# A change to a kernel

A Trainium2 kernel in raw Bass. Each change is traced through the code before it is run; then its result is given, and at the end why.

## The inputs

From the reference program:

~~~python
D_MODEL = 2048
BATCH = 1
SEQ = 256
DEPTH = 1
SG_GROUPS = 8
SG_GROUP_DIM = 128
SG_WIDTH = SG_GROUPS * SG_GROUP_DIM
SG_CHUNK = 128
N_HEADS = 8
N_KV_HEADS = 2
HEAD_DIM = 128
Q_PER_KV = N_HEADS // N_KV_HEADS
Q_WIDTH = N_HEADS * HEAD_DIM
KV_WIDTH = N_KV_HEADS * HEAD_DIM
WINDOW = 128
BLOCK = 128
ROPE_THETA = 500000.0
ROT_DIM = HEAD_DIM // 4
N_BRANCHES = 2
D_FF = 5632
CONV_WIDTH = 3
EPS = 1e-6
MASK_VALUE = -1e30
IN_WIDTH = 2 * SG_WIDTH + Q_WIDTH + 2 * KV_WIDTH + N_BRANCHES * D_MODEL
kernel_name = "hybrid_sgmlp_swa_sink_convffn_block"
_drawn_inputs = setup_inputs
def setup_inputs(seed: int = 0) -> dict:
    key = jax.random.key(seed)
    ks = jax.random.split(key, 20)
    f32 = jnp.float32
    def nrm(k, shape, scale):
        return jax.random.normal(k, shape, f32) * scale
    def gain(k, n):
        return 1.0 + 0.05 * jax.random.normal(k, (DEPTH, n), f32)
    return {
        "x": nrm(ks[0], (BATCH, SEQ, D_MODEL), 1.0),
        "norm_mix_pre": gain(ks[1], D_MODEL),
        "w_in": nrm(ks[2], (DEPTH, D_MODEL, IN_WIDTH), D_MODEL ** -0.5),
        "sg_ln_g": gain(ks[3], SG_WIDTH),
        "sg_ln_b": nrm(ks[4], (DEPTH, SG_WIDTH), 0.02),
        "sg_w": nrm(ks[5], (DEPTH, SG_GROUPS, SG_CHUNK, SG_CHUNK), SG_CHUNK ** -0.5),
        "sg_b": 1.0 + nrm(ks[6], (DEPTH, SG_GROUPS, SG_CHUNK), 0.05),
        "attn_sink": nrm(ks[7], (DEPTH, N_HEADS), 1.0),
        "w_branch_a": nrm(ks[8], (DEPTH, SG_WIDTH, D_MODEL), SG_WIDTH ** -0.5),
        "w_branch_b": nrm(ks[9], (DEPTH, Q_WIDTH, D_MODEL), Q_WIDTH ** -0.5),
        "w_out": nrm(ks[10], (DEPTH, D_MODEL, D_MODEL), D_MODEL ** -0.5),
        "norm_mix_post": gain(ks[11], D_MODEL),
        "norm_ffn_pre": gain(ks[12], D_MODEL),
        "w_up": nrm(ks[13], (DEPTH, D_MODEL, 2 * D_FF), D_MODEL ** -0.5),
        "conv_w": nrm(ks[14], (DEPTH, CONV_WIDTH, 2 * D_FF), CONV_WIDTH ** -0.5),
        "conv_b": nrm(ks[15], (DEPTH, 2 * D_FF), 0.01),
        "w_down": nrm(ks[16], (DEPTH, D_FF, D_MODEL), D_FF ** -0.5),
        "norm_ffn_post": gain(ks[17], D_MODEL),
    }
def setup_inputs(seed=0):
    import zlib
    import numpy as np
    out = dict(_drawn_inputs(seed))
    spreads = {}
    factors = {'sg_ln_b': 5.192, 'attn_sink': 42.656, 'conv_b': 6.996}
    for name, (base, spread) in spreads.items():
        noise = np.random.default_rng([zlib.crc32(name.encode()), seed]).standard_normal(out[name].shape)
        drawn = base * np.exp(spread * noise) if base else spread * noise
        out[name] = __import__('jax').numpy.asarray(drawn.astype(out[name].dtype))
    for name, factor in factors.items():
        out[name] = (out[name] * factor).astype(out[name].dtype)
    return out
~~~

## The kernel

This version passes the check below. Parts that the changes do not touch are left out, as marked.

~~~python
import concourse.bass as bass
from concourse import mybir
P = 128
D = 2048
SEQ = 256
NT = SEQ // P
KD = D // P
SGW = 1024
NG = SGW // P
NH = 8
NKV = 2
QPK = NH // NKV
DFF = 5632
KF = DFF // P
HALF = KF // 2
ROT = 32
ROPE_THETA = 500000.0
EPS = 1e-6
MASK_VALUE = -1e30
SCALE = float(P) ** -0.5
UNIT = 2048
RING = 4
BLK = 512
NB = D // BLK
T_V, T_KV, T_QU, T_MG, T_OUT, T_FFN = 0, 2, 3, 7, 19, 23
UP_TURNS = KF * 2 // 2 // RING
DOWN_UNITS = HALF // 2
DOWN_TURNS = -(-DOWN_UNITS // RING)
HALF_TURNS = UP_TURNS + 2 * DOWN_TURNS
T_END = T_FFN + 2 * HALF_TURNS
N_UNITS = 224
DOWN_STARTS = [T_FFN + UP_TURNS + h * HALF_TURNS + n * DOWN_TURNS for h in range(2) for n in range(2)]
SHORT_TURNS = [t + DOWN_TURNS - 1 for t in DOWN_STARTS]
def skipped(turn):
    return sum(t < turn for t in SHORT_TURNS)
def exists(turn, slot):
    return turn < T_END and not (slot == RING - 1 and turn in SHORT_TURNS)
def counts_for(turn, slot):
    return 1 if exists(turn, slot + 1) or slot == RING - 1 else 2
def build(nc, x, weights, gains, sg_gb, sg_wT, sg_b, sink, conv, ident_in, mask_in, rope_in, out):
    F32, F32R = mybir.dt.float32, mybir.dt.float32r
    ALU, ACT, AX = mybir.AluOpType, mybir.ActivationFunctionType, mybir.AxisListType
    KB = 1024
    base = 1152
    at = {}
    def region(name, size):
        at[name] = region.top
        region.top += size
    region.top = base
    region("w_hi", RING * 8 * KB)
    region("w_lo", RING * 8 * KB)
    region("raw", RING * 8 * KB)
    region("hT", 32 * KB)
    region("A", 32 * KB)
    region("B", 44 * KB)
    region("gain", 8 * KB)
    region("tmp", 8 * KB)
    region("misc", 2 * KB + 256)
    def sb(name, where, off, shape, dt=F32):
        return nc.alloc_sbuf_tensor_at(name, shape, dt, offset=at[where] + off)
    w_hi = [sb(f"w_hi{s}", "w_hi", s * 8 * KB, [P, UNIT], F32R) for s in range(RING)]
    w_lo = [sb(f"w_lo{s}", "w_lo", s * 8 * KB, [P, UNIT], F32R) for s in range(RING)]
    raw = [sb(f"raw{s}", "raw", s * 8 * KB, [P, UNIT]) for s in range(RING)]
    hT_hi = sb("hT_hi", "hT", 0, [P, KD, SEQ], F32R)
    hT_lo = sb("hT_lo", "hT", 16 * KB, [P, KD, SEQ], F32R)
    xn = sb("xn", "A", 0, [P, NT, D])
    x_tok = sb("x_tok", "A", 16 * KB, [P, NT, D])
    aT_hi = sb("aT_hi", "A", 0, [P, NG, SEQ], F32R)
    aT_lo = sb("aT_lo", "A", 8 * KB, [P, NG, SEQ], F32R)
    bT_hi = sb("bT_hi", "A", 16 * KB, [P, NH, SEQ], F32R)
    bT_lo = sb("bT_lo", "A", 24 * KB, [P, NH, SEQ], F32R)
    o_tok = sb("o_tok", "A", 0, [P, NT, D])
    f_tok = sb("f_tok", "A", 0, [P, NT, D])
    vg = sb("vg", "B", 0, [P, NT, SGW])
    uT = sb("uT", "B", 8 * KB, [P, NG, SEQ])
    vzT = sb("vzT", "B", 16 * KB, [P, NG, SEQ])
    ln_g = sb("ln_g", "B", 24 * KB, [P, SGW])
    ln_b = sb("ln_b", "B", 28 * KB, [P, SGW])
    sgb = sb("sgb", "B", 32 * KB, [P, NG, P])
    sgw = sb("sgw", "B", 36 * KB, [P, NG, P])
    v_tok = sb("v_tok", "B", 40 * KB, [P, NT, NKV * P])
    kT = sb("kT", "B", 42 * KB, [P, NKV, SEQ])
    mT_hi = sb("mT_hi", "B", 0, [P, KD, SEQ], F32R)
    mT_lo = sb("mT_lo", "B", 16 * KB, [P, KD, SEQ], F32R)
    g_ffn = sb("g_ffn", "B", 32 * KB, [P, D])
    act_hi = sb("act_hi", "B", 0, [P, HALF, SEQ], F32R)
    act_lo = sb("act_lo", "B", 22 * KB, [P, HALF, SEQ], F32R)
    gain = sb("gain", "gain", 0, [P, D])
    prob = [sb(f"prob{i}", "tmp", i * 2 * KB, [P, NT, SEQ]) for i in range(2)]
    pT = sb("pT", "tmp", 4 * KB, [P, NT, SEQ])
    qT = [sb(f"qT{i}", "tmp", (6 + i) * KB, [P, SEQ]) for i in range(2)]
    sig = [[sb(f"sig{p}{i}", "tmp", (2 * p + i) * KB, [P, SEQ]) for i in range(2)] for p in range(2)]
    squares = sb("squares", "tmp", 0, [P, BLK])
    diag = [sb(f"diag{t}", "tmp", 4 * KB + 512 * t, [P, P]) for t in range(NT)]
    conv_o = [[sb(f"conv_o{p}{i}", "tmp", (2 * p + i) * KB, [P, SEQ]) for i in range(2)] for p in range(2)]
    gelu_o = [sb(f"gelu_o{p}", "tmp", (4 + p) * KB, [P, SEQ]) for p in range(2)]
    prod = [sb(f"prod{p}", "tmp", (6 + p) * KB, [P, SEQ]) for p in range(2)]
    ident = sb("ident", "misc", 0, [P, P])
    convw = sb("convw", "misc", 512, [P, KF, 2, 4])
    small = sb("small", "misc", 512 + 1408, [P, 64])
    mask = sb("mask", "gain", 0, [P, NT, SEQ])
    ropes = sb("ropes", "gain", 2 * KB, [ROT, 2, SEQ])
    rot = sb("rot", "gain", 4 * KB, [ROT, SEQ])
    ssq, msq, rstd = small[:, 0:2], small[:, 2:4], small[:, 4:6]
    ssq4 = small[:, 6:14]
    neg_half = small[:, 14:15]
    mean_var = [small[:, 16 + 2 * t:18 + 2 * t] for t in range(NT)]
    stats = [small[:, 20 + 12 * t:32 + 12 * t] for t in range(NT)]
    gain_row = sb("gain_row", "tmp", 0, [1, D])
    ones_row = sb("ones_row", "gain", 5 * KB, [1, P])
    smax, negm, psum_p, esink = (small[:, 44 + 2 * i:46 + 2 * i] for i in range(4))
    den, rden = small[:, 52:54], small[:, 54:56]
    sinks = small[:, 56:64]
    def one(tensor, n):
        return tensor[:, bass.ds(n, 1), :].rearrange("p o s -> p (o s)")
    bank = [nc.alloc_psum_tensor(f"bank{i}", [P, BLK], F32) for i in range(8)]
    def sem(name):
        return nc.alloc_semaphore(name)
    raw_ready = [sem(f"raw_ready{s}") for s in range(RING)]
    wh_ready, wl_ready, w_used = sem("wh_ready"), sem("wl_ready"), sem("w_used")
# ... lines 121 to 123 left out
    post_in, ffn_gain_in, x_again, last_gain_in = sem("post_in"), sem("ffn_gain_in"), sem("x_again"), sem("last_gain_in")
# ... lines 125 to 129 left out
    vt_done = sem("vt_done")
    rope_copied, rope_turned, rope_sin, rope_cos, rope_done = (
        sem(n) for n in ("rope_copied", "rope_turned", "rope_sin", "rope_cos", "rope_done"))
    u_copied, vz_ready, vz_done = sem("u_copied"), sem("vz_ready"), sem("vz_done")
    sc_ready, sc_read, mx_done, nm_done, exp_done = (
        sem(n) for n in ("sc_ready", "sc_read", "mx_done", "nm_done", "exp_done"))
    den_done, rden_done, p_ready = sem("den_done"), sem("rden_done"), sem("p_ready")
    pt_ready, pt_free, pv_ready, bh_done, bl_free = (
        sem(n) for n in ("pt_ready", "pt_free", "pv_ready", "bh_done", "bl_free"))
    ug_done, a_done, ah_done, al_done = sem("ug_done"), sem("a_done"), sem("ah_done"), sem("al_done")
    sig_done, gated, m_done, mh_done, ml_done = (
        sem(n) for n in ("sig_done", "gated", "m_done", "mh_done", "ml_done"))
    o_ready, o_copied, o_sq = sem("o_ready"), sem("o_copied"), sem("o_sq")
    x1_done, x1_sq, xg_pool, xg_dve, diag_done = (
        sem(n) for n in ("x1_done", "x1_sq", "xg_pool", "xg_dve", "diag_done"))
    c_mid, c_left, c_done, ge_done, pr_done, acth_done, act_done = (
        sem(n) for n in ("c_mid", "c_left", "c_done", "ge_done", "pr_done", "acth_done", "act_done"))
    f_ready, f_done, f_sq, fg_pool, fg_dve, y_done = (
        sem(n) for n in ("f_ready", "f_done", "f_sq", "fg_pool", "fg_dve", "y_done"))
    stored = sem("stored")
    N_PRE, N_V, N_POST, N_FFN, N_LAST = [0, 1], [2, 3], [4, 6], [5, 7], [8, 9]
    V_Q = RING * T_QU
    START_FREE = RING
    def down_bank(h, n):
        return 4 * (1 - h) if n == 0 else 4 * h
    def load_unit(sp, T0, j, r=0):
        turn, slot = T0 + j // RING, j % RING
        if not exists(turn, slot):
            return
        if turn > 0:
            sp.wait_ge(wl_ready, (turn + r) * RING + slot - RING + 1)
        sp.dma_start(raw[slot][:, :], weights[(turn + r) * RING + slot - skipped(turn)]).then_inc(raw_ready[slot], 16)
    def round_unit(act, T0, j, r=0):
        turn, slot = T0 + j // RING, j % RING
        if not exists(turn, slot):
            return
        v = (turn + r) * RING + slot
        act.wait_ge(raw_ready[slot], (turn + r + 1 - (skipped(turn) if slot == RING - 1 else 0)) * 16)
        if turn > 0:
            act.wait_ge(w_used, v - RING + 1)
        act.activation(w_hi[slot][:, :], raw[slot][:, :], ACT.Copy).then_inc(wh_ready, counts_for(turn, slot))
    def rest_unit(dve, T0, j, r=0):
        turn, slot = T0 + j // RING, j % RING
        if not exists(turn, slot):
            return
        dve.wait_ge(wh_ready, (turn + r) * RING + slot + 1)
        count = 2 if (turn, slot) == (0, 3) else counts_for(turn, slot)
        dve.tensor_tensor(w_lo[slot][:, :], raw[slot][:, :], w_hi[slot][:, :], ALU.subtract).then_inc(wl_ready, count)
    block = nc.Block()
    with block:
        @block.sync
        def _(sp):
            half = D // 2
            sp.dma_start(gain_row[:, :], gains[0:1, :]).then_inc(gain_in, 16)
            for c in range(2):
                sp.dma_start(x_tok[:, 0, c * half:(c + 1) * half], x[0][:, c * half:(c + 1) * half]).then_inc(x_in[0][c], 16)
# ... lines 186 to 190 left out
            load_unit(sp, 0, 3)
            sp.dma_start(ln_g[:, :], sg_gb[0:1, :].partition_broadcast(P)).then_inc(sg_in, 16)
            sp.dma_start(ln_b[:, :], sg_gb[1:2, :].partition_broadcast(P)).then_inc(sg_in, 16)
            sp.dma_start(sgb[:, :, :], sg_b.partition_broadcast(P)).then_inc(sg_in, 16)
            sp.dma_start(sgw[:, :, :], sg_wT).then_inc(sg_in, 16)
            sp.dma_start(sinks, sink.partition_broadcast(P)).then_inc(sg_in, 16)
            sp.dma_start(convw[:, :, :, :], conv).then_inc(sg_in, 16)
            for j in range(RING):
# ... lines 199 to 207 left out
            sp.wait_ge(rope_done, NKV + NH)
            sp.dma_start(gain[:, :], gains[1:2, :].partition_broadcast(P)).then_inc(post_in, 16)
            with sp.Fori(0, T_OUT + 2 - (T_MG + 4)) as i:
                for j in range(RING):
                    load_unit(sp, T_MG + 4, j, i)
            sp.wait_ge(w_used, RING * T_OUT)
            for t in range(NT):
                sp.dma_start(x_tok[:, t, :], x[t]).then_inc(x_again, 16)
            sp.dma_start(g_ffn[:, :], gains[2:3, :].partition_broadcast(P)).then_inc(ffn_gain_in, 16)
            with sp.Fori(0, T_FFN - (T_OUT + 2)) as i:
                for j in range(RING):
                    load_unit(sp, T_OUT + 2, j, i)
            for h in range(2):
                T0 = T_FFN + h * HALF_TURNS
                with sp.Fori(0, UP_TURNS) as i:
                    for j in range(RING):
                        load_unit(sp, T0, j, i)
                if h == 0:
                    sp.wait_ge(o_copied, NB * NT)
                    sp.dma_start(gain[:, :], gains[3:4, :].partition_broadcast(P)).then_inc(last_gain_in, 16)
                for n in range(2):
                    for j in range(DOWN_TURNS * RING):
                        load_unit(sp, T0 + UP_TURNS + n * DOWN_TURNS, j)
            for t in range(NT):
                for b in range(NB):
                    col = slice(b * BLK, (b + 1) * BLK)
                    sp.wait_ge(y_done, NB * t + b + 1)
                    sp.dma_start(out[t][:, col], f_tok[:, t, col]).then_inc(stored, 16)
            sp.wait_ge(stored, 16 * NT * NB)
        @block.gpsimd
        def _(pool):
            pool.memset(ones_row[:, :], 1.0).then_inc(ones_set, 1)
            pool.memset(neg_half, -0.5).then_inc(half_set, 1)
            pool.wait_ge(half_set, 1)
            def power(n, t):
                pool.wait_ge(ms_done, n[t] + 1)
                pool.tensor_tensor(rstd[:, t:t + 1], msq[:, t:t + 1], neg_half, ALU.pow).then_inc(rstd_done, 1)
            def rope(n, dst, ahead=0):
                c = n + 1 + ahead
                pool.wait_ge(rope_turned, c)
                pool.tensor_tensor(rot[:, :], rot[:, :], ropes[:, 1, :], ALU.mult).then_inc(rope_sin, 1)
                pool.tensor_tensor(dst, dst, ropes[:, 0, :], ALU.mult).then_inc(rope_cos, 1)
                pool.wait_ge(rope_sin, c)
                pool.wait_ge(rope_cos, c)
                pool.tensor_tensor(dst, dst, rot[:, :], ALU.add).then_inc(rope_done, 1)
            power(N_PRE, 0)
            power(N_PRE, 1)
            pool.wait_ge(wh_ready, 3)
            pool.tensor_tensor(w_lo[2][:, :], raw[2][:, :], w_hi[2][:, :], ALU.subtract).then_inc(pool_lo, 1)
            pool.wait_ge(sg_in, 16 * 6)
            for t in range(NT):
# ... lines 259 to 261 left out
                pool.wait_ge(vmul_done, t + 1)
                pool.tensor_tensor(vg[:, t, :], vg[:, t, :], ln_b[:, :], ALU.add).then_inc(vn_done, 1)
            pool.wait_ge(tables_in, 32)
            for g in range(NKV):
# ... lines 266 to 270 left out
            for t in range(NT):
# ... lines 272 to 276 left out
                power(N_FFN, t)
            pool.wait_ge(last_gain_in, 16)
            for t in range(NT):
                for b in range(2):
                    col = slice(b * BLK, (b + 1) * BLK)
                    pool.wait_ge(f_sq, 2 * t + b + 1)
                    pool.tensor_tensor(f_tok[:, t, col], f_tok[:, t, col], gain[:, col], ALU.mult).then_inc(fg_pool, 1)
            for t in range(NT):
                power(N_LAST, t)
        @block.scalar
        def _(act):
            def square(t, b, src, junk, size, done):
                act.activation(junk, src[:, t, b * size:(b + 1) * size], ACT.Square,
                               accum_out=ssq4[:, NB * t + b:NB * t + b + 1]).then_inc(done, 1)
            def turn_hi(first_bank, n, t, blocks=range(NB)):
                for b in blocks:
                    act.wait_ge(tr_done, n + NB * t + b + 1)
                    act.activation(hT_hi[:, 4 * b:4 * b + 4, t * P:(t + 1) * P],
                                   bank[first_bank + b][:, :].rearrange("p (k s) -> p k s", k=4),
                                   ACT.Copy).then_inc(hh_done, 1)
            def rope_copy(v, b, dst, n):
                act.wait_ge(w_used, v + 1)
                act.activation(dst, bank[b][:, 0:SEQ], ACT.Copy).then_inc(rope_copied, 1)
            def exps(h, p):
                act.wait_ge(nm_done, h + 1)
                for t in range(NT):
                    act.activation(prob[p][:, t, :], prob[p][:, t, :], ACT.Exp, bias=negm[:, t:t + 1],
                                   accum_out=psum_p[:, t:t + 1]).then_inc(exp_done, 1)
                act.activation(esink, negm, ACT.Exp, bias=sinks[:, bass.ds(h, 1)]).then_inc(exp_done, 1)
            def b_hi(h):
                act.wait_ge(pv_ready, h + 1)
                act.activation(one(bT_hi, h), bank[6][:, 0:SEQ], ACT.Copy).then_inc(bh_done, 1)
# ... lines 309 to 355 left out
            def sigmoid(n, i, p, v, guard=True):
                act.wait_ge(w_used, v + 1)
                if guard:
                    act.wait_ge(ml_done, n - 1)
                act.activation(sig[p][i][:, :], bank[2 * p + i][:, 0:SEQ], ACT.Sigmoid).then_inc(sig_done, 1)
            def m_hi(n, p):
                act.wait_ge(m_done, n + 1)
                act.activation(one(mT_hi, n), sig[p][0][:, :], ACT.Copy).then_inc(mh_done, 1)
            def pair(T0, j0, r, n, first=False):
                v = (T0 + r) * RING + j0
                if first:
# ... lines 367 to 373 left out
                    act.wait_ge(a_done, 1)
                    act.activation(aT_hi[:, :, :], uT[:, :, :], ACT.Copy).then_inc(ah_done, 1)
                    b_hi(NH - 1)
                    act.wait_ge(pt_ready, NH)
# ... lines 378 to 393 left out
            for b in range(NB):
                round_unit(act, T_OUT + b, 3)
                for t in range(NT):
                    if t == 0:
                        act.wait_ge(o_ready, b + 1)
                    else:
                        if b < NB - 1:
                            round_unit(act, T_OUT + b, 4)
                            round_unit(act, T_OUT + b, 5)
                        act.wait_ge(w_used, RING * (T_OUT + b + 1))
                    if b + t > 0:
                        act.wait_ge(o_sq, 2 * b + t)
# ... lines 406 to 415 left out
                            if c > 0:
                                act.wait_ge(x1_sq, NB * t + c)
                            square(t, c, x_tok, squares[:, :], BLK, x1_sq)
                if b < NB - 1:
                    round_unit(act, T_OUT + b, 6)
            turn_hi(4, NB * NT, 0)
            turn_hi(0, NB * NT, 1)
            round_unit(act, T_OUT + NB - 1, 6)
            act.wait_ge(x1_sq, NB * NT)
            def up(T0, j0, r, pp, h):
                p = (j0 // 2) % 2
                v = (T0 + r) * RING + j0
                for i in range(2):
                    round_unit(act, T0, j0 + i + 3, r)
                    act.wait_ge(w_used, v + i + 1)
                    act.wait_ge(pr_done, pp + 1)
                    act.activation(conv_o[p][i][:, :], bank[4 * h + 2 * p + i][:, 0:SEQ], ACT.Identity,
                                   scale=convw[:, bass.ds(pp, 1), i, 1], bias=convw[:, bass.ds(pp, 1), i, 3]).then_inc(c_mid, 1)
                act.wait_ge(c_done, START_FREE + 2 * pp + 1)
                act.activation(gelu_o[p][:, :], conv_o[p][0][:, :], ACT.Gelu_apprx_tanh).then_inc(ge_done, 1)
                act.wait_ge(pr_done, pp + 1 + 2)
                act.activation(one(act_hi, pp - HALF * h), prod[p][:, :], ACT.Copy).then_inc(acth_done, 1)
            for h in range(2):
                T0 = T_FFN + h * HALF_TURNS
                with act.Fori(0, UP_TURNS) as i:
                    for q in range(2):
                        up(T0, 2 * q, i, 2 * i + q + HALF * h, h)
                for n in range(2):
                    for j in range(DOWN_TURNS * RING):
                        round_unit(act, T0 + UP_TURNS + n * DOWN_TURNS, j + 3)
            for n in range(2):
                for t in range(NT):
                    for c in range(2):
                        b = 2 * n + c
# ... lines 450 to 455 left out
        def _(dve):
            def mean_square(t):
                dve.tensor_scalar(msq[:, t:t + 1], ssq[:, t:t + 1], 1.0 / D, EPS, ALU.mult, ALU.add).then_inc(ms_done, 1)
            def mean_square_of(t, parts, count):
                dve.tensor_reduce(ssq[:, t:t + 1], ssq4[:, NB * t:NB * t + parts], AX.X, ALU.add).then_inc(red_done, 1)
                dve.wait_ge(red_done, count)
                mean_square(t)
            def turn_lo(first_bank, n, t, blocks=range(NB)):
                for b in blocks:
                    dst = (slice(None), slice(4 * b, 4 * b + 4), slice(t * P, (t + 1) * P))
                    dve.wait_ge(hh_done, n + NB * t + b + 1)
                    dve.tensor_tensor(hT_lo[dst], bank[first_bank + b][:, :].rearrange("p (k s) -> p k s", k=4),
                                      hT_hi[dst], ALU.subtract).then_inc(hl_done, 1)
            def turned(n, src):
                dve.wait_ge(rope_copied, n + 1)
                if not isinstance(n, int) or n > 0:
                    dve.wait_ge(rope_done, n)
                dve.stream_shuffle(rot[:, :], src, [(i + ROT // 2) % ROT for i in range(ROT)]).then_inc(rope_turned, 1)
            def scores(h, p, guard=True):
                dve.wait_ge(sc_ready, h + 1)
                if guard:
                    dve.wait_ge(pt_ready, h - 1)
                dve.scalar_tensor_tensor(prob[p][:, :, :], bank[4][:, :].rearrange("p (t s) -> p t s", t=NT), SCALE,
                                         mask[:, :, :], ALU.mult, ALU.add).then_inc(sc_read, 1)
                dve.wait_ge(sc_read, h + 1)
                dve.tensor_reduce(smax, prob[p][:, :, :], AX.X, ALU.max).then_inc(mx_done, 1)
                dve.wait_ge(mx_done, h + 1)
                dve.tensor_scalar(negm, smax, sinks[:, bass.ds(h, 1)], -1.0, ALU.max, ALU.mult).then_inc(nm_done, 1)
            def probabilities(h, p):
                dve.wait_ge(exp_done, 3 * h + 3)
                dve.tensor_tensor(den, psum_p, esink, ALU.add).then_inc(den_done, 1)
                dve.wait_ge(den_done, h + 1)
                dve.reciprocal(rden, den).then_inc(rden_done, 1)
                dve.wait_ge(rden_done, h + 1)
                for t in range(NT):
                    dve.tensor_scalar(prob[p][:, t, :], prob[p][:, t, :], rden[:, t:t + 1], None, ALU.mult).then_inc(p_ready, 1)
            def copy_pT(h, guard=True):
                dve.wait_ge(pt_ready, h + 1)
                if guard:
                    dve.wait_ge(pv_ready, h)
                dve.tensor_copy(pT[:, :, :], bank[5][:, :].rearrange("p (k s) -> p k s", k=NT)).then_inc(pt_free, 1)
            def vz(h):
                dve.wait_ge(vz_ready, h + 1)
                dve.tensor_tensor(vzT[:, bass.ds(h, 1), :].rearrange("p g (c t) -> p (g c) t", c=NT),
                                  bank[7][:, 0:SEQ].rearrange("p (c t) -> p c t", c=NT),
                                  sgb[:, bass.ds(h, 1), :].broadcast_to([P, NT, P]), ALU.add).then_inc(vz_done, 1)
            def b_lo(h):
                dve.wait_ge(bh_done, h + 1)
                dve.tensor_tensor(one(bT_lo, h), bank[6][:, 0:SEQ], one(bT_hi, h), ALU.subtract).then_inc(bl_free, 1)
# ... lines 505 to 517 left out
            def mixer_norm(t):
                dve.wait_ge(sq_done, 2 * t + 2)
                mean_square_of(t, 2, t + 1)
            def mixer_scale(t, b):
                col = slice(b * BLK, (b + 1) * BLK)
                dve.scalar_tensor_tensor(xn[:, t, col], x_tok[:, t, col], rstd[:, t:t + 1], bank[4 + b][:, :],
                                         ALU.mult, ALU.mult).then_inc(xn_done, 1)
# ... lines 525 to 566 left out
            def merged(n, p):
                for i in range(2):
                    dve.tensor_tensor(sig[p][i][:, :], sig[p][i][:, :], bank[4 + 2 * p + i][:, 0:SEQ], ALU.mult).then_inc(gated, 1)
                dve.wait_ge(gated, 2 * n + 2)
                dve.tensor_tensor(sig[p][0][:, :], sig[p][0][:, :], sig[p][1][:, :], ALU.add).then_inc(m_done, 1)
                dve.wait_ge(mh_done, n + 1)
                dve.tensor_tensor(one(mT_lo, n), sig[p][0][:, :], one(mT_hi, n), ALU.subtract).then_inc(ml_done, 1)
            def pair(T0, j0, r, n, first=False):
# ... lines 575 to 594 left out
                for p in range(2):
                    rest_unit(dve, T0, j0 + 7 + p, r)
                    dve.wait_ge(sig_done, 2 * (n + p) + 2)
                    dve.wait_ge(w_used, v + 4 + p + 1)
                    merged(n + p, p)
            pair(T_MG, 0, 0, 0, first=True)
# ... lines 601 to 604 left out
            def scaled(t, b):
                col = slice(b * BLK, (b + 1) * BLK)
                dve.wait_ge(x1_done, NB * t + b + 1)
                dve.tensor_tensor(o_tok[:, t, col], x_tok[:, t, col], g_ffn[:, col], ALU.mult).then_inc(xg_dve, 1)
            def residual(t):
                dve.wait_ge(x_again, 16 * NT)
                dve.wait_ge(rstd_done, N_POST[t] + 1)
                dve.wait_ge(o_copied, 2 * (NB - 1) + t + 1)
                for b in range(NB):
                    col = slice(b * BLK, (b + 1) * BLK)
                    dve.scalar_tensor_tensor(x_tok[:, t, col], o_tok[:, t, col], rstd[:, t:t + 1], x_tok[:, t, col],
                                             ALU.mult, ALU.add).then_inc(x1_done, 1)
                dve.wait_ge(ffn_gain_in, 16)
                scaled(t, 2)
# ... lines 619 to 626 left out
            def diagonal(t):
                dve.wait_ge(rstd_done, N_FFN[t] + 1)
                dve.tensor_scalar(diag[t][:, :], ident[:, :], rstd[:, t:t + 1], None, ALU.mult).then_inc(diag_done, 1)
            dve.wait_ge(post_in, 16)
            for b in range(NB):
                rest_unit(dve, T_OUT + b, 3)
                for t in range(NT):
                    if t == 1 and b < NB - 1:
                        rest_unit(dve, T_OUT + b, 4)
                        rest_unit(dve, T_OUT + b, 5)
                    dve.wait_ge(o_sq, 2 * b + t + 1)
                    if b == NB - 1:
                        mean_square_of(t, NB, NT + 2 * t + 1)
                    dve.tensor_tensor(o_tok[:, t, b * BLK:(b + 1) * BLK], bank[2 * (b % 2) + t][:, :],
                                      gain[:, b * BLK:(b + 1) * BLK], ALU.mult).then_inc(o_copied, 1)
                    if b == NB - 1:
                        if t == 1:
                            diagonal(0)
                        residual(t)
                if b < NB - 1:
                    rest_unit(dve, T_OUT + b, 6)
            diagonal(1)
            dve.sem_inc(c_done, START_FREE)
            dve.sem_inc(pr_done, 2)
            turn_lo(4, NB * NT, 0)
            turn_lo(0, NB * NT, 1)
            rest_unit(dve, T_OUT + NB - 1, 6)
            def up(T0, j0, r, pp, h):
                p = (j0 // 2) % 2
                for i in range(2):
                    c = conv_o[p][i]
                    src = bank[4 * h + 2 * p + i]
                    rest_unit(dve, T0, j0 + i + 3, r)
                    dve.wait_ge(c_mid, 2 * pp + i + 1)
                    dve.scalar_tensor_tensor(c[:, 1:SEQ], src[:, 0:SEQ - 1], convw[:, bass.ds(pp, 1), i, 0], c[:, 1:SEQ],
                                             ALU.mult, ALU.add).then_inc(c_left, 1)
                    dve.wait_ge(c_left, 2 * pp + i + 1)
                    dve.scalar_tensor_tensor(c[:, 0:SEQ - 1], src[:, 1:SEQ], convw[:, bass.ds(pp, 1), i, 2], c[:, 0:SEQ - 1],
                                             ALU.mult, ALU.add).then_inc(c_done, 1)
                dve.wait_ge(ge_done, pp + 1)
                dve.wait_ge(c_done, START_FREE + 2 * pp + 2)
                dve.tensor_tensor(prod[p][:, :], gelu_o[p][:, :], conv_o[p][1][:, :], ALU.mult).then_inc(pr_done, 1)
                dve.wait_ge(acth_done, pp + 1)
                dve.tensor_tensor(one(act_lo, pp - HALF * h), prod[p][:, :], one(act_hi, pp - HALF * h),
                                  ALU.subtract).then_inc(act_done, 1)
            def f_block(h, n, tiles=range(NT), blocks=range(2)):
                for t in tiles:
                    if (h, n) != (1, 1):
                        dve.wait_ge(w_used, RING * (T_FFN + h * HALF_TURNS + UP_TURNS + (n + 1) * DOWN_TURNS))
                    for c in blocks:
                        if (h, n) == (1, 1):
                            dve.wait_ge(f_ready, 2 * t + c + 1)
                        col = slice((2 * n + c) * BLK, (2 * n + c + 1) * BLK)
                        src = bank[down_bank(h, n) + 2 * t + c]
                        if h == 0:
                            dve.tensor_copy(f_tok[:, t, col], src[:, :]).then_inc(f_done, 1)
                        else:
                            dve.wait_ge(f_done, 4 * n + 2 * t + c + 1)
                            dve.tensor_tensor(f_tok[:, t, col], f_tok[:, t, col], src[:, :], ALU.add).then_inc(f_done, 1)
            for h in range(2):
                T0 = T_FFN + h * HALF_TURNS
# ... lines 688 to 695 left out
                if h == 0:
                    f_block(h, 1)
            dve.wait_ge(last_gain_in, 16)
            for t in range(NT):
                for c in range(2):
# ... lines 701 to 703 left out
                    if c == 1:
                        mean_square_of(t, NB, 3 * NT + t + 1)
                    dve.tensor_tensor(f_tok[:, t, col], f_tok[:, t, col], gain[:, col], ALU.mult).then_inc(fg_dve, 1)
                dve.wait_ge(rstd_done, N_LAST[t] + 1)
                dve.wait_ge(fg_pool, 2 * t + 2)
                dve.wait_ge(fg_dve, 2 * t + 2)
                for b in range(NB):
                    col = slice(b * BLK, (b + 1) * BLK)
                    dve.scalar_tensor_tensor(f_tok[:, t, col], f_tok[:, t, col], rstd[:, t:t + 1], x_tok[:, t, col],
                                             ALU.mult, ALU.add).then_inc(y_done, 1)
        @block.tensor
        def _(pe):
            def passes(dst, a_hi, a_lo, b_hi, b_lo, first, last):
                pe.matmul(dst, a_hi, b_hi, start=first, stop=False)
                pe.matmul(dst, a_hi, b_lo, start=False, stop=False)
                return pe.matmul(dst, a_lo, b_hi, start=False, stop=last)
            def arrived(T0, j, r=0):
                pe.wait_ge(wl_ready, (T0 + r) * RING + j + 1)
            def stationary(T0, j, r, dst, rhs_hi, rhs_lo, ks=range(KD), done=None, turned=0):
                hi = w_hi[j % RING][:, :].rearrange("p (k m) -> p k m", m=P)
                lo = w_lo[j % RING][:, :].rearrange("p (k m) -> p k m", m=P)
                for k in ks:
                    i = k - ks[0]
                    if turned and k % 4 == 0:
                        pe.wait_ge(hl_done, turned + k // 4 + 1)
                    last = passes(dst, hi[:, k, :], lo[:, k, :], rhs_hi[:, i, :], rhs_lo[:, i, :], i == 0, i == len(ks) - 1)
                if done is None:
                    last.then_inc(w_used, 1)
            def tokens(T0, banks, src_hi, src_lo, waits=None, ready=None, order=None):
                for t, c in order or [(t, c) for t in range(NT) for c in range(RING)]:
                    if t == 0:
                        arrived(T0, c)
                    if waits:
                        waits(t, c)
                    hi = w_hi[c][:, :].rearrange("p (k n) -> p k n", n=BLK)
                    lo = w_lo[c][:, :].rearrange("p (k n) -> p k n", n=BLK)
                    for kk in range(4):
                        k = 4 * c + kk
                        tt = slice(t * P, (t + 1) * P)
                        last = passes(banks[t][:, :], src_hi[:, k, tt], src_lo[:, k, tt], hi[:, kk, :], lo[:, kk, :],
                                      k == 0, k == KD - 1)
                    if t == NT - 1:
                        last.then_inc(w_used, 1)
                    elif ready is not None and c == RING - 1:
                        last.then_inc(ready, 1)
            def turn_block(src, first_bank, t, b, rhs):
                for k in range(4):
                    dst = bank[first_bank + b][:, k * P:(k + 1) * P]
                    part = src[:, t, (4 * b + k) * P:(4 * b + k + 1) * P]
                    if rhs is ident:
                        last = pe.transpose(dst, part, ident[:, :])
                    else:
                        last = pe.matmul(dst, part, rhs[:, :], start=True, stop=True)
                last.then_inc(tr_done, 1)
            def scores(h, p, guard=True):
                pe.wait_ge(rope_done, NKV + h + 1)
                if guard:
                    pe.wait_ge(sc_read, h)
                g = kv_of(h, p)
                for t in range(NT):
                    last = pe.matmul(bank[4][:, t * SEQ:(t + 1) * SEQ], qT[p][:, t * P:(t + 1) * P], g, start=True, stop=True)
                last.then_inc(sc_ready, 1)
            def kv_of(h, p):
                return kT[:, bass.ds(h // QPK, 1), :].rearrange("p g s -> p (g s)")
            def turn_probs(h, p):
                pe.wait_ge(p_ready, 2 * h + 2)
                pe.wait_ge(pt_free, h + 1)
                for t in range(NT):
                    for k in range(NT):
                        last = pe.transpose(bank[5][:, k * SEQ + t * P:k * SEQ + (t + 1) * P],
                                            prob[p][:, t, k * P:(k + 1) * P], ident[:, :])
                last.then_inc(pt_ready, 1)
            def values(h, g):
                pe.wait_ge(pt_free, h + 2)
                pe.wait_ge(bl_free, h + 1)
                for k in range(NT):
                    last = pe.matmul(bank[6][:, 0:SEQ], v_tok[:, k, g * P:(g + 1) * P], pT[:, k, :],
                                     start=k == 0, stop=k == NT - 1)
                last.then_inc(pv_ready, 1)
            def spatial(h, guard=True):
                if guard:
                    pe.wait_ge(vz_done, h)
                for c in range(NT):
                    last = pe.matmul(bank[7][:, c * P:(c + 1) * P], vg[:, c, h * P:(h + 1) * P], sgw[:, h, :],
                                     start=True, stop=True)
                last.then_inc(vz_ready, 1)
            def head(h, T0):
                p = h % 2
# ... lines 792 to 819 left out
            def v_waits(t, c):
                if (t, c) == (1, 0):
                    for b in range(NB):
                        pe.wait_ge(xn_done, NB + b + 1)
                        turn_block(xn, 4, 1, b, ident)
                pe.wait_ge(hl_done, NB * t + c + 1)
                if (t, c) == (0, 2):
                    pe.wait_ge(pool_lo, 1)
# ... lines 828 to 849 left out
            def branches(T0, j, r, p, guard):
                arrived(T0, j, r)
                if guard is not None:
                    pe.wait_ge(gated, guard)
                stationary(T0, j, r, bank[4 + 2 * p][:, 0:SEQ], aT_hi, aT_lo, ks=range(0, 8), done=False)
                stationary(T0, j, r, bank[5 + 2 * p][:, 0:SEQ], bT_hi, bT_lo, ks=range(8, 16))
# ... lines 856 to 883 left out
            for b in range(NB):
                def o_waits(t, c):
                    if b == 0 and t == 0:
                        if c == 0:
                            pe.wait_ge(sig_done, 2 * KD)
                        pe.wait_ge(ml_done, 4 * c + 4)
                    if b >= 2 and c == 0:
                        pe.wait_ge(o_copied, 2 * (b - 2) + t + 1)
                tokens(T_OUT + b, bank[2 * (b % 2):2 * (b % 2) + 2], mT_hi, mT_lo, waits=o_waits, ready=o_ready)
            for t in range(NT):
# ... lines 894 to 900 left out
            def down(T1, j, h, first_bank, tiles=range(NT), blocks=range(2)):
                slot = j % RING
                if 0 in tiles and 0 in blocks:
                    arrived(T1, j)
                    pe.wait_ge(act_done, HALF * h + 2 * j + 2)
                hi = w_hi[slot][:, :].rearrange("p (k c n) -> p k c n", k=2, c=2)
                lo = w_lo[slot][:, :].rearrange("p (k c n) -> p k c n", k=2, c=2)
                for kk in range(2):
                    k = 2 * j + kk
                    first, final = k == 0, k == HALF - 1
                    for t in tiles:
                        tt = slice(t * P, (t + 1) * P)
                        dst = [bank[first_bank + 2 * t + c][:, :] for c in range(2)]
                        for c in blocks:
                            pe.matmul(dst[c], act_hi[:, k, tt], hi[:, kk, c, :], start=first, stop=False)
                        for c in blocks:
                            pe.matmul(dst[c], act_hi[:, k, tt], lo[:, kk, c, :], start=False, stop=False)
                        for c in blocks:
                            last = pe.matmul(dst[c], act_lo[:, k, tt], hi[:, kk, c, :], start=False, stop=final)
                if len(tiles) == NT:
                    last.then_inc(w_used, counts_for(T1 + j // RING, slot))
                return last
            for h in range(2):
                T0 = T_FFN + h * HALF_TURNS
                if h == 1:
                    pe.wait_ge(f_done, 4)
                with pe.Fori(0, UP_TURNS) as i:
                    for j in range(RING):
                        arrived(T0, j, i)
                        pe.wait_ge(c_done, (i + UP_TURNS * h) * RING + j + 1)
                        stationary(T0, j, i, bank[4 * h + j][:, 0:SEQ], hT_hi, hT_lo,
                                   turned=NB * (2 * NT - 1) if (h, j) == (0, 0) else 0)
                for n in range(2):
                    T1 = T0 + UP_TURNS + n * DOWN_TURNS
                    first_bank = down_bank(h, n)
                    if n == 0 and h == 1:
                        pe.wait_ge(f_done, 8)
                    if n == 1:
                        pe.wait_ge(c_done, START_FREE + 2 * HALF * (h + 1))
                    split = DOWN_UNITS - RING if (h, n) == (1, 1) else DOWN_UNITS
                    for j in range(split):
                        down(T1, j, h, first_bank)
                    if split < DOWN_UNITS:
                        for t, blocks in ((0, [0, 1]), (1, [0]), (1, [1])):
                            for j in range(split, DOWN_UNITS):
                                last = down(T1, j, h, first_bank, [t], blocks)
                            last.then_inc(f_ready, len(blocks))
def _constants():
    import numpy as np
    ident = np.eye(P, dtype=np.float32)
    q = np.arange(P)[:, None, None] + P * np.arange(NT)[None, :, None]
    k = np.arange(SEQ)[None, None, :]
    mask = np.where(np.abs(k - q) <= P, 0.0, MASK_VALUE).astype(np.float32)
    pos = np.arange(SEQ, dtype=np.float32)
    inv = np.float32(ROPE_THETA) ** (-np.arange(0, ROT, 2, dtype=np.float32) / np.float32(ROT))
    ang = (pos[None, :] * inv[:, None]).astype(np.float32)
    cos, sin = np.cos(ang).astype(np.float32), np.sin(ang).astype(np.float32)
    rope = np.stack([np.concatenate([cos, cos]), np.concatenate([-sin, sin])], axis=1)
    return ident, mask, np.ascontiguousarray(rope)
def _pack(w_in, w_a, w_b, w_out, w_up, w_down):
    import numpy as np
    units = []
    def rows(w, k0, nk, c0, nc_):
        return w[k0 * P:(k0 + nk) * P, c0:c0 + nc_].reshape(nk, P, nc_).transpose(1, 0, 2)
    def add(*parts):
        units.append(np.concatenate([p.reshape(P, -1) for p in parts], axis=1))
    u0, v0, q0 = 0, SGW, 2 * SGW
# ... lines 968 to 997 left out
def kernel(x, norm_mix_pre, w_in, sg_ln_g, sg_ln_b, sg_w, sg_b, attn_sink, w_branch_a, w_branch_b, w_out,
# ... lines 999 to 1022 left out
    args = [nc.dram_tensor(k, v.shape, mybir.dt.from_np(v.dtype), kind="ExternalInput").ap() for k, v in arrays.items()]
    out = nc.dram_tensor("out", (NT, P, D), mybir.dt.float32, kind="ExternalOutput").ap()
# ... lines 1025 to 1028 left out
~~~

## The check

Each version is built for the chip and then run in the instruction-level simulator with its race detector on. The run must end, and the outputs must be finite and agree with the reference within bounds. A version can fail by a data race, a semaphore race, a deadlock, NaN or inf, wrong values, a read of memory that it has not written, or a refusal by the build. The simulator fills memory that was never written with NaN and refuses most reads of bytes that still belong to an earlier tile.

## Change 1, to the kernel above

~~~diff
--- before.py
+++ after.py
@@ -63,6 +63,7 @@
     raw = [sb(f"raw{s}", "raw", s * 8 * KB, [P, UNIT]) for s in range(RING)]
     hT_hi = sb("hT_hi", "hT", 0, [P, KD, SEQ], F32R)
     hT_lo = sb("hT_lo", "hT", 16 * KB, [P, KD, SEQ], F32R)
+    hT = sb("hT", "hT", 0, [P, 2, KD, SEQ], F32R)
     xn = sb("xn", "A", 0, [P, NT, D])
     x_tok = sb("x_tok", "A", 16 * KB, [P, NT, D])
     aT_hi = sb("aT_hi", "A", 0, [P, NG, SEQ], F32R)
@@ -95,6 +96,8 @@
     conv_o = [[sb(f"conv_o{p}{i}", "tmp", (2 * p + i) * KB, [P, SEQ]) for i in range(2)] for p in range(2)]
     gelu_o = [sb(f"gelu_o{p}", "tmp", (4 + p) * KB, [P, SEQ]) for p in range(2)]
     prod = [sb(f"prod{p}", "tmp", (6 + p) * KB, [P, SEQ]) for p in range(2)]
+    up_o = [[sb(f"up_o{p}{i}", "gain", (2 * p + i) * KB, [P, SEQ]) for i in range(2)] for p in range(2)]
+    up_lo = [[sb(f"up_lo{p}{i}", "gain", (4 + 2 * p + i) * KB, [P, SEQ]) for i in range(2)] for p in range(2)]
     ident = sb("ident", "misc", 0, [P, P])
     convw = sb("convw", "misc", 512, [P, KF, 2, 4])
     small = sb("small", "misc", 512 + 1408, [P, 64])
@@ -142,6 +145,7 @@
     o_ready, o_copied, o_sq = sem("o_ready"), sem("o_copied"), sem("o_sq")
     x1_done, x1_sq, xg_pool, xg_dve, diag_done = (
         sem(n) for n in ("x1_done", "x1_sq", "xg_pool", "xg_dve", "diag_done"))
+    lo_out, up_free = sem("lo_out"), sem("up_free")
     c_mid, c_left, c_done, ge_done, pr_done, acth_done, act_done = (
         sem(n) for n in ("c_mid", "c_left", "c_done", "ge_done", "pr_done", "acth_done", "act_done"))
     f_ready, f_done, f_sq, fg_pool, fg_dve, y_done = (
@@ -222,10 +226,10 @@
                 with sp.Fori(0, UP_TURNS) as i:
                     for j in range(RING):
                         load_unit(sp, T0, j, i)
-                if h == 0:
-                    sp.wait_ge(o_copied, NB * NT)
-                    sp.dma_start(gain[:, :], gains[3:4, :].partition_broadcast(P)).then_inc(last_gain_in, 16)
                 for n in range(2):
+                    if (h, n) == (1, 1):
+                        sp.wait_ge(c_done, 2 * KF)
+                        sp.dma_start(gain[:, :], gains[3:4, :].partition_broadcast(P)).then_inc(last_gain_in, 16)
                     for j in range(DOWN_TURNS * RING):
                         load_unit(sp, T0 + UP_TURNS + n * DOWN_TURNS, j)
             for t in range(NT):
@@ -428,10 +432,12 @@
                 for i in range(2):
                     round_unit(act, T0, j0 + i + 3, r)
                     act.wait_ge(w_used, v + i + 1)
+                    act.activation(up_lo[p][i][:, :], bank[4 * h + 2 * p + i][:, SEQ:2 * SEQ], ACT.Copy).then_inc(lo_out, 1)
+                    act.wait_ge(up_free, START_FREE + 2 * pp + i + 1)
                     act.wait_ge(pr_done, pp + 1)
-                    act.activation(conv_o[p][i][:, :], bank[4 * h + 2 * p + i][:, 0:SEQ], ACT.Identity,
+                    act.activation(conv_o[p][i][:, :], up_o[p][i][:, :], ACT.Identity,
                                    scale=convw[:, bass.ds(pp, 1), i, 1], bias=convw[:, bass.ds(pp, 1), i, 3]).then_inc(c_mid, 1)
-                act.wait_ge(c_done, START_FREE + 2 * pp + 1)
+                act.wait_ge(c_done, 2 * pp + 1)
                 act.activation(gelu_o[p][:, :], conv_o[p][0][:, :], ACT.Gelu_apprx_tanh).then_inc(ge_done, 1)
                 act.wait_ge(pr_done, pp + 1 + 2)
                 act.activation(one(act_hi, pp - HALF * h), prod[p][:, :], ACT.Copy).then_inc(acth_done, 1)
@@ -646,7 +652,7 @@
                 if b < NB - 1:
                     rest_unit(dve, T_OUT + b, 6)
             diagonal(1)
-            dve.sem_inc(c_done, START_FREE)
+            dve.sem_inc(up_free, START_FREE)
             dve.sem_inc(pr_done, 2)
             turn_lo(4, NB * NT, 0)
             turn_lo(0, NB * NT, 1)
@@ -655,7 +661,9 @@
                 p = (j0 // 2) % 2
                 for i in range(2):
                     c = conv_o[p][i]
-                    src = bank[4 * h + 2 * p + i]
+                    src = up_o[p][i]
+                    dve.wait_ge(lo_out, 2 * pp + i + 1)
+                    dve.tensor_tensor(src[:, :], bank[4 * h + 2 * p + i][:, 0:SEQ], up_lo[p][i][:, :], ALU.add).then_inc(up_free, 1)
                     rest_unit(dve, T0, j0 + i + 3, r)
                     dve.wait_ge(c_mid, 2 * pp + i + 1)
                     dve.scalar_tensor_tensor(c[:, 1:SEQ], src[:, 0:SEQ - 1], convw[:, bass.ds(pp, 1), i, 0], c[:, 1:SEQ],
@@ -664,7 +672,7 @@
                     dve.scalar_tensor_tensor(c[:, 0:SEQ - 1], src[:, 1:SEQ], convw[:, bass.ds(pp, 1), i, 2], c[:, 0:SEQ - 1],
                                              ALU.mult, ALU.add).then_inc(c_done, 1)
                 dve.wait_ge(ge_done, pp + 1)
-                dve.wait_ge(c_done, START_FREE + 2 * pp + 2)
+                dve.wait_ge(c_done, 2 * pp + 2)
                 dve.tensor_tensor(prod[p][:, :], gelu_o[p][:, :], conv_o[p][1][:, :], ALU.mult).then_inc(pr_done, 1)
                 dve.wait_ge(acth_done, pp + 1)
                 dve.tensor_tensor(one(act_lo, pp - HALF * h), prod[p][:, :], one(act_hi, pp - HALF * h),
@@ -719,16 +727,24 @@
                 return pe.matmul(dst, a_lo, b_hi, start=False, stop=last)
             def arrived(T0, j, r=0):
                 pe.wait_ge(wl_ready, (T0 + r) * RING + j + 1)
-            def stationary(T0, j, r, dst, rhs_hi, rhs_lo, ks=range(KD), done=None, turned=0):
+            def stationary(T0, j, r, dst, rhs_hi, rhs_lo, ks=range(KD), done=True):
                 hi = w_hi[j % RING][:, :].rearrange("p (k m) -> p k m", m=P)
                 lo = w_lo[j % RING][:, :].rearrange("p (k m) -> p k m", m=P)
                 for k in ks:
                     i = k - ks[0]
+                    last = passes(dst, hi[:, k, :], lo[:, k, :], rhs_hi[:, i, :], rhs_lo[:, i, :], i == 0, i == len(ks) - 1)
+                if done:
+                    last.then_inc(w_used, 1)
+            def stationary_halves(T0, j, r, dst, turned=0):
+                hi = w_hi[j % RING][:, :].rearrange("p (k m) -> p k m", m=P)
+                lo = w_lo[j % RING][:, :].rearrange("p (k m) -> p k m", m=P)
+                for k in range(KD):
                     if turned and k % 4 == 0:
                         pe.wait_ge(hl_done, turned + k // 4 + 1)
-                    last = passes(dst, hi[:, k, :], lo[:, k, :], rhs_hi[:, i, :], rhs_lo[:, i, :], i == 0, i == len(ks) - 1)
-                if done is None:
-                    last.then_inc(w_used, 1)
+                    pe.matmul(dst[:, :].rearrange("p (a s) -> p a s", a=2), hi[:, k, :], hT[:, :, k, :],
+                              start=k == 0, stop=k == KD - 1)
+                    last = pe.matmul(dst[:, 0:SEQ], lo[:, k, :], hT_hi[:, k, :], start=False, stop=k == KD - 1)
+                last.then_inc(w_used, 1)
             def tokens(T0, banks, src_hi, src_lo, waits=None, ready=None, order=None):
                 for t, c in order or [(t, c) for t in range(NT) for c in range(RING)]:
                     if t == 0:
@@ -927,16 +943,15 @@
                 with pe.Fori(0, UP_TURNS) as i:
                     for j in range(RING):
                         arrived(T0, j, i)
-                        pe.wait_ge(c_done, (i + UP_TURNS * h) * RING + j + 1)
-                        stationary(T0, j, i, bank[4 * h + j][:, 0:SEQ], hT_hi, hT_lo,
-                                   turned=NB * (2 * NT - 1) if (h, j) == (0, 0) else 0)
+                        pe.wait_ge(up_free, (i + UP_TURNS * h) * RING + j + 1)
+                        stationary_halves(T0, j, i, bank[4 * h + j], turned=NB * (2 * NT - 1) if (h, j) == (0, 0) else 0)
                 for n in range(2):
                     T1 = T0 + UP_TURNS + n * DOWN_TURNS
                     first_bank = down_bank(h, n)
                     if n == 0 and h == 1:
                         pe.wait_ge(f_done, 8)
                     if n == 1:
-                        pe.wait_ge(c_done, START_FREE + 2 * HALF * (h + 1))
+                        pe.wait_ge(up_free, START_FREE + 2 * HALF * (h + 1))
                     split = DOWN_UNITS - RING if (h, n) == (1, 1) else DOWN_UNITS
                     for j in range(split):
                         down(T1, j, h, first_bank)
~~~

### Trace

1. Hunks in order.
 - `hT` aliases hT_hi and hT_lo as [P, 2, KD, SEQ] F32R.
 - `up_o` takes gain bytes 0 to 4 KiB and `up_lo` takes 4 to 8 KiB.
 - Semaphores lo_out and up_free are new.
 - SP moves the last gain load to (h, n) == (1, 1), behind c_done 2*KF.
 - ACT `up` copies columns SEQ:2*SEQ to up_lo, waits on up_free, and reads up_o; its c_done wait loses START_FREE.
 - DVE primes up_free in place of c_done, adds bank and up_lo into up_o, and then convolves up_o.
 - PE: `stationary` loses `turned` and its `done` default changes; `stationary_halves` is new; the up loop and the n == 1 wait use up_free.

2. Does the alias address the right bytes? hT_hi is 16*256*4 = 16384 bytes at offset 0, and hT_lo starts at 16 KB. hT[:, 0] is therefore hT_hi and hT[:, 1] is hT_lo, both F32R. `hT[:, :, k, :]` has element steps 4096 and 1, all within one partition's row. Its bytes are written by `turn_hi` and `turn_lo` before use, as step 4 checks.

3. Is the matmul legal and the sum right? The output is 2*256 = 512 fp32, one 2 KiB bank, the limit the Trainium skill's PSUM page gives. At k = 0 the start matmul covers all 512 columns and sets their bits, so the `lo` matmul with start=False adds in columns 0:256. Columns 0:256 gather w_hi*h_hi + w_lo*h_hi, and columns 256:512 gather w_hi*h_lo. Their sum is the old three passes. At k = 15 the wide matmul has stop=True and one more narrow matmul with start=False follows. The same page says that last_mm acts like no flag, so the narrow one still accumulates. w_used rises on that last matmul.

4. First trip, unit 0 in bank 0, which now writes the upper half too. The transposes of tile t = 1 sat in banks 0 to 3. turned = 4*3 = 12, so k = 0 waits hl_done >= 13. With 8 counts from the first norm and 4 for t = 0, count 13 is t = 1, b = 0, after the last read of bank 0. The waits at k = 4, 8, 12 are 14, 15, 16, so each hT slice has both halves and both tiles. Units 1 to 3 come later on PE, after 16. Closed by `pe.wait_ge(hl_done, turned + k // 4 + 1)`.

5. Bank reuse. Unit u waits up_free >= u+1. The priming gives 4 and unit u-4's add brings 4+(u-4)+1 = u+1. Could ACT's read of the upper half still be under way? The add of that unit waits `lo_out, 2 * pp + i + 1`, so up_free stands for both readers. For unit 4 the value is 5; for unit 43, in h = 0, it is 44. ACT and DVE do not share a bank at once: lo_out orders the pair, and ACT's next copy goes to another bank.

6. up_lo and up_o reuse, p alternating. ACT writes up_lo[p][i] at pp after having waited for the add of pp-2 through `up_free, START_FREE + 2 * pp + i + 1` in that earlier trip. DVE rewrites up_o[p][i] at pp after the ACT read of pp-2 (c_mid waited), after its own first read (c_left waited) and its second (c_done, 2*pp+2 waited before prod). The read of up_o after the add on DVE itself passes through up_free, ACT, c_mid, so it does not rest on queue order.

7. Does c_done still count correctly? The priming of 4 is gone and the printed waits are 2pp+1, 2pp+2 and 88. Two increments per pp and 44 values of pp give 88 = 2*KF. Printed uses all match. For up_free the n == 1 wait is 4+44 = 48 for h = 0 and 4+88 = 92 for h = 1, exactly the totals after 22 and 44 pairs.

8. Is the gain region free? The last old reader is `o_copied` on DVE; `residual(1)` waits o_copied >= 8 before `diagonal(1)` and `sem_inc(up_free, ...)`. ACT's first up_lo write waits w_used of unit 0, which PE issues behind up_free and hl_done. mask, ropes, rot and ones_row were overlaid by `gain` already. At the other end, the DMA waits c_done 88; that implies every c_left, c_mid and add, so no up_o or up_lo access remains. The readers of `gain` on Pool and DVE wait `last_gain_in, 16`.

9. Can the SP wait lock the ring? Before (1, 1) SP has issued all up units of h = 1 and 11 units of n = 0. The units `up` rounds ahead (three) lie in n = 0, and loading unit 4 of n = 0 waits for the remainder of its unit 0, which DVE makes inside `up`. Later ones come after `up` on DVE, when c_done is 88. Nothing in `up` needs an n = 1 unit, so no cycle.

10. New waits inside a trip. For unit u: ACT rounds u+3, waits w_used u+1, copies, then waits for the add. DVE waits lo_out, adds, then `rest_unit` u+3, whose rounding ACT already issued. PE needs wl_ready u+1, made at trip u-3, and up_free from unit u-4. SP loads u+3 behind the remainder of u-1, made at trip u-4. All look backward, so no deadlock appears.

11. Semaphore races. up_free is raised by DVE only, and consecutive adds are separated by the c_mid wait. The priming precedes PE's first unit. lo_out is raised by ACT only, its copies separated by the up_free wait.

12. Operand legality: the ACT copy reads fp32 PSUM. The DVE add has one PSUM input and one SBUF input, within the Trainium skill's limit of one from PSUM. The convolution now reads two SBUF inputs starting at partition 0, so quadrants match.

13. `done=True` with `if done`: branches' `done=False` still adds nothing, and the default still increments. Callers in the parts left out (head, pair) cannot be checked.

14. No fault was found. The riskiest new access is the overlay of up_o and up_lo on `gain`, closed by `sp.wait_ge(c_done, 2 * KF)` and the o_copied wait in `residual`. Some doubt stays over the stop flag followed by a further accumulation and over the two-dimensional moving operand. The forecast is a pass.

Verdict before the run: it passes the check (chance of passing: 84 in 100).

### Result

The version read memory that it had not written, or went out of bounds.

~~~text
RuntimeError: Attempt to read data for sbuf tensor hT_63 (id: 20) accessed memory that's potentially conflicting with
  - hT_hi_61 (line 60, 
~~~

## Trying a fix

The simulator refuses a read made through tensor `hT_63` because the same bytes are held by another allocation, `hT_hi_61`; the message is cut after that first entry, inside its location. The added `hT` allocates 32 KiB at offset 0 of region "hT", over `hT_hi` (bytes 0 to 16 KiB) and `hT_lo` (16 to 32 KiB). `turn_hi` and `turn_lo` write through the two old tensors, and nothing printed writes through `hT`. The first reader is `hT[:, :, k, :]` in `stationary_halves`, and no wait can change which tensor holds the bytes. Step 2 compared addresses only. One allocation has to serve writers and readers, so `hT` stays and the other two names become slices of it, which leaves every use alone. `up_o` and `up_lo` are each written and read under their own name.

~~~diff
--- before.py
+++ after.py
@@ -62,7 +62,6 @@
     w_lo = [sb(f"w_lo{s}", "w_lo", s * 8 * KB, [P, UNIT], F32R) for s in range(RING)]
     raw = [sb(f"raw{s}", "raw", s * 8 * KB, [P, UNIT]) for s in range(RING)]
-    hT_hi = sb("hT_hi", "hT", 0, [P, KD, SEQ], F32R)
-    hT_lo = sb("hT_lo", "hT", 16 * KB, [P, KD, SEQ], F32R)
     hT = sb("hT", "hT", 0, [P, 2, KD, SEQ], F32R)
+    hT_hi, hT_lo = hT[:, 0, :, :], hT[:, 1, :, :]
     xn = sb("xn", "A", 0, [P, NT, D])
     x_tok = sb("x_tok", "A", 16 * KB, [P, NT, D])
~~~

Writers and readers now share tensor `hT`, with unchanged addresses, shapes and dtype, so the refused read finds its own bytes. The slices are access patterns, indexed again as `hi[:, kk, c, :]` already is; a left-out use that needs a tensor handle is a small risk. The failure came before any up unit was complete, so the `stop` ahead of the last narrow matmul and the overlay on `gain` remain untested. The counts in the trace hold on recount, which favours a pass. Chance of passing: 83 in 100.

The patched version stopped with an error in the simulator.

~~~text
RuntimeError: I-5916: start=False matmul into bank0 outside an open accumulation group in that PSUM bank (none started, already stopped, or the data belongs to another group): missing start=True?
~~~

### A second try, on top of the first

The ownership refusal is gone, so the first cause held; a second fault that it hid now shows. The message refuses a `start=False` matmul into bank0, where no group is open. It numbers the instruction but not k, and its parenthesis lists several reasons. In `stationary_halves` the wide matmul starts the group at k = 0. At k = 15 it carries `stop=k == KD - 1`, and the narrow `lo` matmul follows with `start=False` after that stop. This fits "already stopped"; step 3 argued only from the chip's flags. The stop has to come last. From k = 1 the narrow matmul goes first and the wide one, over all 512 columns, carries the stop. Only k = 0 needs the wide one first, to start the group.

~~~diff
--- before.py
+++ after.py
@@ -741,7 +741,10 @@
                     if turned and k % 4 == 0:
                         pe.wait_ge(hl_done, turned + k // 4 + 1)
-                    pe.matmul(dst[:, :].rearrange("p (a s) -> p a s", a=2), hi[:, k, :], hT[:, :, k, :],
-                              start=k == 0, stop=k == KD - 1)
-                    last = pe.matmul(dst[:, 0:SEQ], lo[:, k, :], hT_hi[:, k, :], start=False, stop=k == KD - 1)
+                    if k > 0:
+                        pe.matmul(dst[:, 0:SEQ], lo[:, k, :], hT_hi[:, k, :], start=False, stop=False)
+                    last = pe.matmul(dst[:, :].rearrange("p (a s) -> p a s", a=2), hi[:, k, :], hT[:, :, k, :],
+                                     start=k == 0, stop=k == KD - 1)
+                    if k == 0:
+                        pe.matmul(dst[:, 0:SEQ], lo[:, k, :], hT_hi[:, k, :], start=False, stop=False)
                 last.then_inc(w_used, 1)
             def tokens(T0, banks, src_hi, src_lo, waits=None, ready=None, order=None):
~~~

Every narrow matmul now falls between the start at k = 0 and the stop at k = 15, and each product is still added once. `w_used` rises on the wide matmul at k = 15, the last of the unit, and the `hl_done` waits stay ahead of both. The main risk is that a narrow write inside a wider group is itself what was refused. The `gain` overlay has not yet run, but its waits hold on recount. Chance of passing: 82 in 100.

The patched version passed the check.

The run confirms that both refusals are gone and the whole check passes, the `gain` overlay included; the patched version was not run on a chip. The last patch only quiets the check: it issues the same products, and the PSUM page gives the stop flag no effect. It gives up no overlap and no part of the change. Another place would be the flags alone, `stop=False` on the wide matmul.

## Why change 1 failed

Two rules of the checker decide this case. The first comes from the check's statement: most reads of bytes have to go through the allocation through which they were written; a whole tensor and its slices count as one allocation, as the patched version shows. Before the change, `passes` read `hT_hi` and `hT_lo` under the names that wrote them.

The second comes from the message of the first try's run: in this kernel a `start=False` matmul needs an accumulation group that is still open in its bank. Before the change every matmul of an up unit covered the same columns, and `passes` put `stop=last` on the last of them. In `stationary_halves` the wide matmul carried the stop, and a narrow accumulation followed it.

Neither rule is a fault of the arithmetic. The bytes were written in place, and `pe.wait_ge(hl_done, turned + k // 4 + 1)` orders the first unit's reads after them. The Trainium skill's PSUM page gives last_mm the effect of no flag, so a later matmul without the start flag still adds. The failing version on a chip is not run.

The trace in hindsight. Step 2 went wrong. It found the right addresses and closed with "Its bytes are written by `turn_hi` and `turn_lo` before use", without asking under which name.

Step 8 looked at overlays on `gain` by time of use alone. Those new tensors, `up_o` and `up_lo`, are written under their own names before being read, so that ownership question closes, and the patched version ran with them.

Step 3 is right about the chip's flags, but it took them for the checker's rule. The run after the first try refused a matmul outside an open group, and the patched version passed with the stop on the unit's last matmul. Step 14 named this doubt and still forecast a pass. Its other doubt, over the two-dimensional moving operand, was unfounded: the patched version keeps that operand.

To carry over. When a change adds a second tensor over bytes that existing tensors hold, check that the bytes it reads were written through the same allocation, be it the whole tensor or a slice of it; right addresses and right waits do not satisfy this checker. When it mixes wide and narrow matmuls in one accumulation group, check also that no matmul with `start=False` follows the stop, even where the chip ignores that flag.
